# A change to a kernel

A Trainium2 kernel in raw Bass. Each change is traced through the code before it is run; then its result is given, and at the end why.

## The inputs

From the reference program:

~~~python
D_MODEL = 2048
BATCH = 1
SEQ = 256
DEPTH = 2
N_META = 16
HEAD_DIM = 64
SSM_WIDTH = D_MODEL // 2
SSM_GROUP = 16
SSM_GROUPS = SSM_WIDTH // SSM_GROUP
SSM_STATE = 64
FOX_WIDTH = D_MODEL // 4
FOX_HEADS = FOX_WIDTH // HEAD_DIM
DSA_WIDTH = D_MODEL - SSM_WIDTH - FOX_WIDTH
DSA_HEADS = DSA_WIDTH // HEAD_DIM
KV_RANK = D_MODEL // 16
IDX_HEADS = 16
IDX_DIM = 64
TOPK_MAX = 256
ROPE_THETA = 500000.0
ROT_DIM = HEAD_DIM // 4
D_FF = 11 * D_MODEL // 4
CONV_WIDTH = 3
Q_BLOCK = 128
LN_EPS = 1e-5
RMS_EPS = 1e-6
NEG_INF = -1e30
DT_MIN = 0.001
DT_MAX = 0.1
ALPHA = (2.0 * DEPTH) ** 0.25
BETA = (8.0 * DEPTH) ** -0.25
IN_SPLITS = (SSM_WIDTH, FOX_WIDTH, FOX_WIDTH, FOX_WIDTH, FOX_HEADS, DSA_WIDTH, KV_RANK,
             IDX_HEADS * IDX_DIM, IDX_DIM, IDX_HEADS)
IN_WIDTH = sum(IN_SPLITS)
SPLIT_POINTS = tuple(int(s) for s in np.cumsum(IN_SPLITS)[:-1])
GROUP_SPLIT_POINTS = (SSM_WIDTH, SSM_WIDTH + FOX_WIDTH)
kernel_name = 'hybrid_s5_fox_dsa_trunk'
~~~

The reference program's inputs, by name, type and shape:

~~~text
x: float32 [1, 256, 2048]
meta_tokens: float32 [16, 2048]
ln_in_g: float32 [2048]
ln_in_b: float32 [2048]
w_in: float32 [2, 2048, 4312]
ssm_lam_re: float32 [2, 64, 64]
ssm_lam_im: float32 [2, 64, 64]
ssm_log_dt: float32 [2, 64]
ssm_b_re: float32 [2, 64, 64, 16]
ssm_b_im: float32 [2, 64, 64, 16]
ssm_c_re: float32 [2, 64, 16, 64]
ssm_c_im: float32 [2, 64, 16, 64]
ssm_d: float32 [2, 1024]
ssm_glu_w: float32 [2, 1024, 1024]
ssm_glu_b: float32 [2, 1024]
fox_f_bias: float32 [2, 8]
kv_norm_g: float32 [2, 128]
w_kv_up: float32 [2, 128, 1024]
mix_norm_g: float32 [2, 2048]
w_out: float32 [2, 2048, 2048]
ln1_g: float32 [2, 2048]
ln1_b: float32 [2, 2048]
w_up: float32 [2, 2048, 11264]
conv_w: float32 [2, 3, 11264]
conv_b: float32 [2, 11264]
w_down: float32 [2, 5632, 2048]
ln2_g: float32 [2, 2048]
ln2_b: float32 [2, 2048]
~~~

## The kernel

This version passes the check below. Parts that the changes do not touch are left out, as marked.

~~~python
from contextlib import ExitStack
import concourse.bass as bass
import numpy as np
from concourse import mybir
F32 = mybir.dt.float32
F32R = mybir.dt.float32r
ALU = mybir.AluOpType
ACT = mybir.ActivationFunctionType
AX_X = mybir.AxisListType.X
P = 128
D_MODEL, SEQ, N_META, DEPTH = 2048, 256, 16, 2
NT = SEQ + N_META
HEAD = 64
SSM_W, GROUP, STATE = D_MODEL // 2, 16, 64
HEADS = 8
KV_RANK = 128
IDX_HEADS = 16
TOPK = min(256, SEQ // 4)
D_FF = 11 * D_MODEL // 4
ALPHA = (2.0 * DEPTH) ** 0.25
# ... lines 21 to 27 left out
DT = D_MODEL // P
FT = D_FF // P
UT = SSM_W // P
ST = SSM_W // GROUP * STATE // P
MASK_T = 96
QT = [(s, min(MASK_T, NT - s)) for s in range(0, NT, MASK_T)]
# ... lines 34 to 42 stand in the diff
def first_block(layer, phase):
    names = list(PHASES)
    return layer * BLOCKS_PER_LAYER + sum(PHASES[n][0] * PHASES[n][1] for n in names[:names.index(phase)])
def first_group(layer, phase):
    names = list(PHASES)
    return layer * GROUPS_PER_LAYER + sum(PHASES[n][0] for n in names[:names.index(phase)])
# ... lines 49 to 55 stand in the diff
CH = 4
NJ = NT // CH
PW = CH + 1
GROUPS_IN = PHASES["in"][0]
# ... lines 60 to 65 left out
IN_BLOCKS = PHASES["in"][0] * PHASES["in"][1]
CHUNKS = DT // 2
PIVOT = 3 * DT // 4
LAST_T0 = (N_META - 2, N_META)
# ... lines 70 to 77 stand in the diff
for _name, _cols in (("ident", P), ("ones", P), ("perm", P), ("rope_c", NT), ("rope_s", NT), ("time", NT),
                     ("causal", MASK_T), ("sel", 2 * HEADS), ("later", NT // 2)):
    CONST[_name] = (_at, _cols)
# ... lines 81 to 84 left out
for _name, _cols in (("ln_in_g", DT), ("ln_in_b", DT), ("ln1_g", DEPTH * DT), ("ln1_b", DEPTH * DT),
                     ("ln2_g", DEPTH * DT), ("ln2_b", DEPTH * DT), ("mix_g", DEPTH * DT),
                     ("conv", DEPTH * FT * 8), ("glu_b", DEPTH * UT),
                     ("d_skip", DEPTH * UT), ("kv_g", DEPTH), ("f_bias", DEPTH),
                     ("lam_re", DEPTH * ST), ("lam_im", DEPTH * ST), ("log_dt", DEPTH * ST)):
# ... lines 90 to 95 stand in the diff
            return ctx.enter_context(nc.semaphore(name))
        base = (nc.sbuf_base + 63) // 64 * 64
        cursor = {"at": base}
        def place(name, shape, dt=F32, at=None):
            size = 4 * int(np.prod(shape[1:]))
            where = cursor["at"] if at is None else at
            t = nc.alloc_sbuf_tensor_at(name, shape, dt, offset=where)
            if at is None:
                cursor["at"] += (size + 31) // 32 * 32
            return t, where + (size + 31) // 32 * 32
        h, _ = place("h", [P, DT, NT])
        x_lo, _ = place("x_lo", [P, DT, NT], F32R, at=base)
        raw, _ = place("raw", [P, SLOTS, KB, 2 * P])
        w_hi, _ = place("w_hi", [P, SLOTS, KB, 2 * P], F32R)
        par, _ = place("par", [P, PARAM_COLS])
        ones, _ = place("ones_p", [P, P])
        rstd, _ = place("rstd", [P, NT])
        low = cursor["at"]
        x_hi, e = place("x_hi", [P, DT, NT], F32R, at=low)
        high = e
        g_hi, e = place("g_hi", [P, FT, NT], F32R, at=high)
        g_lo, ffn_end = place("g_lo", [P, FT, NT], F32R, at=e)
# ... lines 118 to 121 left out
        w_lo, e = place("w_lo", [P, SLOTS, KB, 2 * P], F32R, at=e)
# ... lines 123 to 126 left out
        sq_first, _ = place("sq_first", [P, DT, NT], at=high)
        sq_down, e = place("sq_down", [P, DT, NT], at=w_lo_end)
        assert e <= end, (e, end)
        proj, e = place("proj", [P, 36, NT], at=high)
        kv, e = place("kv", [P, 8, NT], at=e)
# ... lines 132 to 137 stand in the diff
        ident_r, e = place("ident_r", [P, MASK_T], F32R, at=e)
        causal_r, e = place("causal_r", [P, MASK_T], F32R, at=e)
        sel_r, e = place("sel_r", [P, 2 * HEADS], F32R, at=e)
        mixer_end = e
        sq_out, _ = place("sq_out", [P, DT, NT], at=mixer_end)
# ... lines 143 to 154 left out
        y_at = (end - DT * NT * 4) // 32 * 32
        assert e <= y_at and w_lo_end <= y_at
        y_hi, e = place("y_hi", [P, DT, NT], F32R, at=y_at)
# ... lines 158 to 162 left out
        more_lo, e = place("in_lo_b", [P, SLOTS // 2, KB, 2 * P], F32R, at=e)
        in_lo.append(more_lo)
# ... lines 165 to 179 left out
        ps = ctx.enter_context(nc.psum_tensor("ps", [P, 8, 512], F32))
# ... lines 181 to 183 left out
        def rope_tile(r):
            if r < 9:
                return proj[:, IQ0 + r - 1 if r else IK, :]
            return proj[:, DQ0 + r - 9, :] if r < 13 else kv[:, r - 13, :]
        def squares_of(n):
            return (sq_down if n % 2 == 0 else sq_out) if n else sq_first
        def chunk(c):
            return slice(4 * c, 4 * c + 4) if c < PIVOT // 4 else slice(PIVOT + 2 * c - 6, PIVOT + 2 * c - 4)
# ... lines 192 to 198 stand in the diff
            o = PARAM[name][0] + at
            return par[0:rows, o:o + n]
        w_loaded = [sem(f"w_loaded{s}") for s in range(SLOTS)]
        block_used = sem("block_used")
        hi_made, in_lo_made, lo_made = sem("hi_made"), sem("in_lo_made"), sem("lo_made")
        psum_free = sem("psum_free")
# ... lines 205 to 228 left out
        ysq, ysd, ynorm, yt_mm, yt_made = (sem(n) for n in ("ysq", "ysd", "ynorm", "yt_mm", "yt_made"))
        yhi_made, ylo_made = sem("yhi_made"), sem("ylo_made")
# ... lines 231 to 236 left out
        def _(sp):
            for c in range(4):
                sp.dma_start(h[:, 4 * c:4 * c + 4, :], x[:, 4 * c:4 * c + 4, :]).then_inc(x_loaded[c], 16)
            sp.dma_start(par[:, :], params).then_inc(par_loaded, 16)
# ... lines 241 to 251 stand in the diff
                            sp.wait_ge(free, it * SLOTS + (count + b + 1))
                            sp.dma_start(raw[:, b, :, :], src).then_inc(w_loaded[b], 16)
            for c in range(4):
# ... lines 255 to 271 left out
        def _(pe):
            def products(l, phase, rhs, ready, t0=0):
                groups, blocks, body = PHASES[phase]
                b0, g0 = first_block(l, phase), first_group(l, phase)
                s0 = first_low(l, phase)
                with pe.Fori(0, groups // body) as it:
                    for g in range(body):
                        pe.wait_ge(psum_free, it * body + g0 + g + 1)
                        for b in range(blocks):
                            n = g * blocks + b
                            slot = (b0 + n) % SLOTS
                            pe.wait_ge(lo_made, it * (body * blocks) + (s0 + n + 1))
                            split_block(phase, slot, b, 2 * (g % 2), blocks * KB, rhs, ready if g == 0 else None, t0)
                        if phase != "up" and g == 2:
                            pe.wait_ge(h_summed, it * body + (PIVOT // 2 * (2 * l + (phase == "down")) + 2))
                            for k in range(2):
                                mm = pe.matmul(ps[:, 4, 0:NT], ones[:, :], hsum[:, k, :], start=k == 0, stop=k == 1)
                            mm.then_inc(pivot_made, 1)
            def split_block(phase, slot, b, bank, tiles, rhs, ready=None, t0=0):
                lo_w = w_low(phase, slot)
                for kk in range(KB):
                    k = b * KB + kk
                    if ready and k % 2 == 0:
                        pe.wait_ge(*ready(k))
                    hi, lo = (part[:, t0:NT] for part in rhs(k))
                    for j in range(2):
                        acc = ps[:, bank + j, t0:NT]
                        cols = slice(j * P, j * P + P)
                        pe.matmul(acc, lo_w[:, kk, cols], hi, start=k == 0, stop=False)
                        pe.matmul(acc, w_hi[:, slot, kk, cols], lo, start=False, stop=False)
                        mm = pe.matmul(acc, w_hi[:, slot, kk, cols], hi, start=False, stop=k == tiles - 1)
                mm.then_inc(block_used, 1)
            def x_parts(k):
                return x_hi[:, k, :], x_lo[:, k, :]
            def first_norm_sums():
                for k in range(DT):
                    if k % 4 == 0:
                        pe.wait_ge(x_loaded[k // 4], 16)
                    mm = pe.matmul(ps[:, 4, 0:NT], ones[:, :], h[:, k, :], start=k == 0, stop=k == DT - 1)
# ... lines 311 to 315 left out
            def layer_norm_sums(n):
                for g in range(PIVOT // 2, 8):
                    pe.wait_ge(centered, norm_base(n) + 4 + g - PIVOT // 2)
# ... lines 319 to 376 left out
            def in_blocks(l, g, blocks):
                if blocks[0] == 0:
                    pe.wait_ge(psum_free, first_group(l, "in") + g + 1)
                for b in blocks:
                    pe.wait_ge(in_lo_made, first_low(l, "in") + 4 * g + b + 1)
                    split_block("in", (first_block(l, "in") + 4 * g + b) % SLOTS, b, 2 * (g % 2), DT, x_parts,
                                (lambda k: (xlo_made, CHUNKS * 2 * l + k // 2 + 1)) if g == 0 else None)
            def side_products(l, step, half):
# ... lines 385 to 401 left out
                if half < len(kvs):
# ... lines 403 to 405 left out
                    if step % 2 and half:
                        pe.wait_ge(p_read, l * UT + step // 2 + 1)
                    if l * 8 + t:
# ... lines 409 to 414 stand in the diff
                ke = qs + qn
                b = slice(64 * (hd % 2), 64 * (hd % 2) + 64)
                s = ps[0:qn, S_BANKS[n % 3], 0:ke]
# ... lines 418 to 452 left out
            def transpose_values(l):
                for n in range(2 * NQ):
# ... lines 455 to 457 left out
                    for t in range(4):
                        src = proj[:, FV0 + t, ks:ks + kn] if n < NQ else kv[:, 4 + t, ks:ks + kn]
                        mm = pe.transpose(ps[0:kn, V_BANKS[n], t * P:t * P + P], src, const("ident"))
                    mm.then_inc(vt_made, 1)
            def index_scores(l, n):
# ... lines 463 to 467 left out
                pe.matmul(ps[0:qn, 4 + n % 4, 0:qs + qn], proj[b, IQ0 + j // 2, qs:qs + qn],
                          proj[b, IK, 0:qs + qn], start=True, stop=True).then_inc(idx_mm, 1)
            def gate_group(l, g):
                pe.wait_ge(psum_free, first_group(l, "glu") + g + 1)
                for b in range(2):
                    n = 2 * g + b
                    pe.wait_ge(w_loaded[n % SLOTS], ((first_block(l, "glu") + n) // SLOTS + 1) * 16)
                    for kk in range(KB):
                        for j in range(2):
                            k = b * KB + kk
                            mm = pe.matmul(ps[:, 2 * (g % 2) + j, 0:NT], raw[:, n % SLOTS, kk, j * P:j * P + P],
                                           proj[:, U0 + k, :], start=k == 0, stop=k == 7)
                    mm.then_inc(block_used, 1)
            def output_transposes(l, kind, q):
# ... lines 482 to 489 stand in the diff
                mm.then_inc(yt_mm, 1)
            pe.wait_ge(ones_made, 1)
            first_norm_sums()
            for l in range(DEPTH):
# ... lines 494 to 496 left out
                for step in range(STEPS):
                    more = step + 1 < GROUPS_IN
                    m = step // 2
                    pe.wait_ge(psum_free, first_group(l, "in") + max(step - 1, 0) + 1 + 2)
# ... lines 501 to 528 left out
                for q, (qs, qn) in enumerate(QT):
# ... lines 530 to 544 left out
                pe.wait_ge(psum_free, first_group(l, "glu") + 4 + 2)
                for n in range(UNITS + 3):
                    if n == UNITS // 2:
                        pe.wait_ge(bias_made, l + 1)
                    if n < UNITS:
                        scores(l, n)
                    if 2 <= n < UNITS + 2:
# ... lines 552 to 554 left out
                    if n == GATE_NORM:
                        pe.wait_ge(glu_summed, l + 1)
                        for j in range(2):
                            mm = pe.matmul(ps[:, 0, 0:NT], ones[:, :], gate_sq[:, 6 + j, :], start=j == 0, stop=j == 1)
# ... lines 559 to 567 stand in the diff
                products(l, "down", lambda k: (g_hi[:, k, :], g_lo[:, k, :]), lambda k: (g_made, FT * l + k + 2),
                         LAST_T0[1] if l == DEPTH - 1 else 0)
                pe.wait_ge(psum_free, first_group(l, "down") + 8 + 2)
                layer_norm_sums(ln + 1)
        @block.scalar
        def _(act):
            def cast(l, phase, n, loop=0):
                b = first_block(l, phase) + n
                slot = b % SLOTS
                act.wait_ge(w_loaded[slot], loop * (16 // SLOTS) + (b // SLOTS + 1) * 16)
                if b >= SLOTS:
                    act.wait_ge(block_used, loop + (b - SLOTS + 1))
                act.activation(w_hi[:, slot, :, :], raw[:, slot, :, :], ACT.Copy).then_inc(hi_made, 1)
            def layer_norm(n, gain, shift):
                if n == 0:
# ... lines 583 to 586 left out
                    act.activation(rstd[:, :], ps[:, 6, 0:NT], ACT.Sqrt, bias=LN_EPS, scale=1.0 / D_MODEL).then_inc(dev_made, 1)
                else:
                    pivot_square(n, 4)
                    act.wait_ge(spread_made, n)
                    act.activation(rstd[:, :], rstd[:, :], ACT.Sqrt, bias=LN_EPS).then_inc(dev_made, 1)
                for c in range(CHUNKS):
                    act.wait_ge(scaled, CHUNKS * n + c + 1)
                    for k in range(2 * c, 2 * c + 2):
                        last = act.activation(h[:, k, :], h[:, k, :], ACT.Identity, bias=param(shift[0], shift[1] + k),
                                              scale=param(gain[0], gain[1] + k))
                    last.then_inc(h_made, 1)
                    if n < 2 * DEPTH:
                        act.wait_ge(h_made, CHUNKS * n + c + 1)
                        act.activation(x_hi[:, 2 * c:2 * c + 2, :], h[:, 2 * c:2 * c + 2, :], ACT.Copy).then_inc(xhi_made, 1)
# ... lines 601 to 604 left out
            for n in range(SLOTS):
                cast(0, "in", n)
            act.wait_ge(par_loaded, 16)
            layer_norm(0, ("ln_in_g", 0), ("ln_in_b", 0))
            for l in range(DEPTH):
                ln = 2 * l + 1
                act.activation(small[:, 0, :], param("log_dt", l * ST, ST), ACT.Exp).then_inc(dt_made, 1)
                cast(l, "in", 4)
# ... lines 613 to 618 left out
                def read_group(g):
                    act.wait_ge(block_used, first_block(l, "in") + 4 * (g + 1))
                    bank = 2 * (g % 2)
                    dst, src = proj[:, 2 * g:2 * g + 2, :], ps[:, bank:bank + 2, 0:NT]
# ... lines 623 to 625 left out
                    if 2 * g == CKV:
                        for half in range(2):
                            act.activation(proj[64 * half:64 * half + 64, IK, :], ps[64:P, bank + 1, 0:NT], ACT.Copy)
                    act.activation(dst, src, ACT.Copy).then_inc(psum_free, 1)
# ... lines 630 to 645 left out
                def read_kernel(m):
                    act.wait_ge(k_mm, l * UT + m + 1)
                    for e in range(4):
                        rows = slice(32 * e, 32 * e + 32)
                        last = act.activation(kexp[rows, :, e, :], ps[rows, 6, 0:P].rearrange("p (k q) -> p k q", k=CH), ACT.Copy)
                    last.then_inc(kexp_made, 1)
# ... lines 652 to 659 left out
                for step in range(STEPS):
# ... lines 661 to 664 left out
                    if step == MS_STEP + 1:
                        act.wait_ge(ckv_ms, l + 1)
                        act.activation(rstd[:, :], ps[:, 7, 0:NT], ACT.Sqrt, bias=RMS_EPS, scale=1.0 / KV_RANK).then_inc(ckv_sd, 1)
# ... lines 668 to 695 left out
                def gate_out(g):
                    if g < 4:
                        act.wait_ge(block_used, first_block(l, "glu") + 2 * (g + 1))
                        for j in range(2):
                            sg = act.activation(yssm[:, 2 * g + j, :], ps[:, 2 * (g % 2) + j, 0:NT], ACT.Sigmoid,
                                                bias=param("glu_b", l * UT + 2 * g + j))
                        sg.then_inc(psum_free, 1)
                    if g:
                        act.wait_ge(glu_made, 4 * l + g)
                        act.activation(gate_sq[:, 2 * g - 2:2 * g, :], yssm[:, 2 * g - 2:2 * g, :], ACT.Square).then_inc(glu_sq, 1)
# ... lines 706 to 715 left out
                def output_squares(kind, q):
                    n = 6 * l + NQ * kind + q
                    qn = QT[q][1]
                    act.wait_ge(o_read, l * UNITS + (kind + 1) * UNITS // 2 - (NQ - 1 - q))
# ... lines 720 to 730 left out
                def high_part(c):
                    if c < 2:
                        act.wait_ge(ymul, 2 * l + c + 1)
                    else:
                        act.wait_ge(yt_made, 6 * l + NQ * (c - 1))
                    src = yssm[:, 4 * c:4 * c + 4, :] if c < 2 else proj[:, 4 * c - 8:4 * c - 4, :]
                    act.activation(y_hi[:, 4 * c:4 * c + 4, :], src, ACT.Copy).then_inc(yhi_made, 1)
                for n in range(UNITS + 3):
                    if n < UNITS:
                        qs, qn = QT[n % NQ]
                        act.wait_ge(max_made, l * UNITS + n + 1)
                        if n >= 3:
                            act.wait_ge(ptr_made, l * UNITS + n - 2)
# ... lines 744 to 746 left out
                    if n >= 3:
# ... lines 748 to 750 left out
                        act.wait_ge(den_made, l * UNITS + m + 1)
                        act.wait_ge(o_made, l * UNITS + m + 1)
                        act.activation(y_tok[0:qn, kind, q, hd * HEAD:(hd + 1) * HEAD], ps[0:qn, 7, 0:HEAD], ACT.Copy,
                                       scale=stat[0:qn, 2, m % 4:m % 4 + 1]).then_inc(o_read, 1)
# ... lines 755 to 762 stand in the diff
                        output_deviations(0)
                    if n == FOX_NORM + 13:
                        high_part(2)
                    if n >= UNITS:
                        output_squares(1, n - UNITS)
                output_deviations(1)
                for n in range(SLOTS - 1):
                    cast(l, "out", n)
                high_part(3)
                cast(l, "out", SLOTS - 1)
                for n in range(SLOTS, PHASES["out"][0] * PHASES["out"][1]):
                    cast(l, "out", n)
                for c in range(4):
                    pivot_square(ln, c)
                for n in range(4):
                    cast(l, "up", n)
                layer_norm(ln, ("ln1_g", l * DT), ("ln1_b", l * DT))
                def convolve(g, odd, i=0):
                    n = FT * l + g
# ... lines 782 to 788 left out
                    act.wait_ge(block_used, i * 4 + (first_block(l, "up") + 4 * (g + 1)))
# ... lines 790 to 792 left out
                    act.wait_ge(psum_free, i + (first_group(l, "up") + g + 3))
# ... lines 794 to 796 left out
                with act.Fori(0, FT - 2, 2) as i:
                    for e in range(2):
                        for n in range(4):
                            cast(l, "up", 4 * (e + 1) + n, loop=i * 4)
                        convolve(e, e, i)
                for n in range(4):
                    cast(l, "up", 4 * (FT - 1) + n)
                convolve(FT - 2, 0)
                for n in range(4):
                    cast(l, "down", n)
                convolve(FT - 1, 1)
                blocks = PHASES["down"][1]
                for n in range(4, 8 * blocks):
                    cast(l, "down", n)
                    if 7 * blocks + 4 <= n < 7 * blocks + 8:
                        pivot_square(ln + 1, n - 7 * blocks - 4)
                if l + 1 < DEPTH:
                    for n in range(SLOTS):
                        cast(l + 1, "in", n)
                layer_norm(ln + 1, ("ln2_g", l * DT), ("ln2_b", l * DT))
        @block.vector
        def _(dve):
            steps = {"n": 0}
            def mark(ins):
                steps["n"] += 1
                ins.then_inc(dve_step, 1)
                return steps["n"]
# ... lines 824 to 827 left out
            def low_part(l, phase, n, loop=0):
                b = first_block(l, phase) + n
                slot = b % SLOTS
                dve.wait_ge(hi_made, loop + (first_split(l, phase) + n + 1))
                dve.tensor_tensor(w_low(phase, slot), raw[:, slot, :, :], w_hi[:, slot, :, :].bitcast(F32),
                                  ALU.subtract).then_inc(in_lo_made if phase == "in" else lo_made, 1)
            def first_norm_stats():
                dve.wait_ge(mean_made, 1)
                for c in range(4):
                    h4 = h[:, 4 * c:4 * c + 4, :]
                    dve.scalar_tensor_tensor(out=h4, in0=spread(ps[:, 4, 0:NT], 4), scalar=-1.0 / D_MODEL, in1=h4,
                                             op0=ALU.mult, op1=ALU.add).then_inc(centered, 1)
                for c in range(1, 4):
# ... lines 841 to 843 left out
                    mark(dve.tensor_tensor(sq_first[:, 0:4, :], sq_first[:, 0:4, :], sq_first[:, 4 * c:4 * c + 4, :], ALU.add))
                after()
                dve.tensor_tensor(sq_first[:, 0:2, :], sq_first[:, 0:2, :], sq_first[:, 2:4, :], ALU.add).then_inc(sq_summed, 1)
            def take_pivot(n, c):
# ... lines 848 to 850 left out
                dve.scalar_tensor_tensor(out=h[:, t, :], in0=spread(ps[:, 4, 0:NT], t.stop - t.start), scalar=-1.0 / (P * PIVOT),
                                         in1=h[:, t, :], op0=ALU.mult, op1=ALU.add).then_inc(centered, 1)
            def fold_squares(n, c):
# ... lines 854 to 857 left out
                if c < 3:
                    mark(dve.tensor_tensor(sq[:, 0:4, :], sq[:, 0:4, :], sq[:, 4 * c:4 * c + 4, :], ALU.add))
                else:
                    mark(dve.tensor_tensor(sq[:, 0:2, :], sq[:, 0:2, :], sq[:, 2:4, :], ALU.add))
                    after()
                    dve.tensor_tensor(sq[:, 0:2, :], sq[:, 0:2, :], sq[:, PIVOT:PIVOT + 2, :], ALU.add).then_inc(sq_summed, 1)
            def layer_norm(n, low_parts=None):
                if n:
                    take_pivot(n, 4)
                    if low_parts:
                        low_part(*low_parts, 0)
# ... lines 869 to 874 left out
                    def unshift(c):
                        h4 = h[:, 4 * c:4 * c + 4, :]
                        return mark(dve.tensor_tensor(h4, h4, spread(shift, 4), ALU.add))
# ... lines 878 to 880 left out
                    dve.scalar_tensor_tensor(out=rstd[:, :], in0=ps[:, 6, 0:NT], scalar=1.0 / D_MODEL, in1=shift_sq,
                                             op0=ALU.mult, op1=ALU.subtract).then_inc(spread_made, 1)
                    if low_parts:
                        low_part(*low_parts, 1)
# ... lines 885 to 887 left out
                mark(dve.reciprocal(rstd[:, :], rstd[:, :]))
                after()
                for c in range(CHUNKS + 2):
                    if c < CHUNKS:
                        if n and c % 2 == 0:
                            after(unshifted[c // 2])
                        h2 = h[:, 2 * c:2 * c + 2, :]
                        dve.tensor_tensor(h2, h2, spread(rstd[:, :], 2), ALU.mult).then_inc(scaled, 1)
                    if n and c in (0, 2, 4):
                        unshifted.append(unshift(c // 2 + 1))
                    if low_parts and c in ((3, 5) if n else (1, 3, 5, 7)):
                        low_part(*low_parts, c // 2 + (1 if n else 0))
                    if c >= 2 and n < 2 * DEPTH:
                        dve.wait_ge(xhi_made, CHUNKS * n + c - 1)
                        t = slice(2 * c - 4, 2 * c - 2)
                        dve.tensor_tensor(x_lo[:, t, :], h[:, t, :], x_hi[:, t, :].bitcast(F32),
# ... lines 904 to 918 stand in the diff
                        dve.wait_ge(pivot_made, 2 * (2 * l + (phase == "down")) + 1)
                    if g == 0:
                        dve.tensor_copy(hsum[:, :, :], h2).then_inc(h_summed, 1)
                    else:
                        dve.wait_ge(h_summed, n)
                        dve.tensor_tensor(hsum[:, :, :], hsum[:, :, :], h2, ALU.add).then_inc(h_summed, 1)
            def turns_of(l, m):
# ... lines 926 to 933 left out
                mark(dve.tensor_scalar(turns[:, 1, :, :], turns[:, 0, :, :], ROUND, ROUND, ALU.add, ALU.subtract))
# ... lines 935 to 940 left out
            def input_terms(m):
# ... lines 942 to 945 left out
                for c in range(2):
                    last = dve.tensor_tensor(two[:, 4 * c:4 * c + 4, :, :], tripled(b_st[:, m, 1 - c, :, :], CH, 2),
                                             tripled(im[:, c, :, :], GROUP, 3), ALU.mult)
                mark(last)
            def input_powers(l, m):
# ... lines 951 to 955 left out
                for half in range(2):
                    rows = slice(64 * half, 64 * half + 64)
                    last = dve.tensor_tensor(
                        abp[rows, :, :, :, GROUP * half:GROUP * half + GROUP].rearrange("p s c e q -> p (c e) s q"),
                        terms[rows, 0, :, 0:CH, :], terms[rows, 1, :, 0:CH, :], ALU.subtract)
                last.then_inc(abp_made, 1)
            def output_terms(l, m):
# ... lines 963 to 965 left out
                for c in range(2):
                    last = dve.tensor_tensor(terms[:, 1, 4 * c:4 * c + 4, :, :], tripled(c_st[:, m, 1 - c, :, :], PW, 2),
                                             tripled(a_im[:, m, c, :, :], GROUP, 3), ALU.mult)
                mark(last)
            def output_powers(l, m):
# ... lines 971 to 974 left out
                for half in range(2):
                    rows = slice(64 * half, 64 * half + 64)
                    last = dve.tensor_tensor(
                        cap[rows, m % 2, :, :, :, GROUP * half:GROUP * half + GROUP].rearrange("p c e k q -> p (c e) k q"),
                        terms[rows, 0, :, :, :], terms[rows, 1, :, :, :], ALU.add)
                last.then_inc(cap_made, 1)
            def kernel_skip(l, m):
                n = l * UT + m
                dve.wait_ge(kexp_made, n + 1)
                dve.scalar_tensor_tensor(out=kexp[:, 0, :, :], in0=const("ident").rearrange("p (e q) -> p e q", e=4),
                                         scalar=param("d_skip", n), in1=kexp[:, 0, :, :], op0=ALU.mult, op1=ALU.add).then_inc(skip_made, 1)
# ... lines 986 to 1004 left out
            def make_states(l, m):
# ... lines 1006 to 1009 left out
                dve.tensor_tensor(states[:, :, :, :], t1, t2, ALU.add).then_inc(s_made, 1)
            dve.memset(rstd[:, :], 0.0).then_inc(psum_free, 2)
            dve.wait_ge(par_loaded, 16)
            layer_norm(0, (0, "in"))
            for l in range(DEPTH):
# ... lines 1015 to 1084 left out
                def rope(r):
# ... lines 1086 to 1089 left out
                    dve.tensor_tensor(rope_tile(r), rope_tile(r), side[:, 0, :], ALU.add).then_inc(roped, 1)
                def side_work(step, half):
# ... lines 1092 to 1096 left out
                    if step == MS_STEP and half == 0:
                        dve.wait_ge(psum_free, first_group(l, "in") + CKV // 2 + 1 + 2)
# ... lines 1099 to 1162 left out
                for q, (qs, qn) in enumerate(QT):
                    last = dve.tensor_scalar(iw_tok[0:qn, q, 0:24], ps[0:qn, 6, 32 * q:32 * q + 24], IDX_HEADS ** -0.5, None,
                                             ALU.mult)
                last.then_inc(iw_made, 1)
                dve.wait_ge(iw_made, l + 1)
                def gate_apply(g):
                    dve.wait_ge(psum_free, first_group(l, "glu") + g + 3)
                    y2 = yssm[:, 2 * g:2 * g + 2, :]
                    dve.tensor_tensor(y2, y2, proj[:, U0 + 2 * g:U0 + 2 * g + 2, :], ALU.mult).then_inc(glu_made, 1)
                for n in range(IDX_HEADS * NQ):
                    j, q = n // NQ, n % NQ
                    qs, qn = QT[q]
                    acc = work[0:qn, 0, q, 0:qs + qn]
                    src, wt = relu[0:qn, n % 4, 0:qs + qn], iw_tok[0:qn, q, 8 + j:9 + j]
                    dve.wait_ge(idx_relu, l * 48 + n + 1)
                    if j == 0:
                        dve.tensor_scalar(acc, src, wt, None, ALU.mult).then_inc(idx_used, 1)
                    else:
                        dve.wait_ge(idx_used, l * 48 + n - 2)
                        dve.scalar_tensor_tensor(out=acc, in0=src, scalar=wt, in1=acc, op0=ALU.mult,
                                                 op1=ALU.add).then_inc(idx_used, 1)
# ... lines 1184 to 1198 left out
                def sparse_bias():
                    for q, (qs, qn) in enumerate(QT):
# ... lines 1201 to 1203 left out
                    for q, (qs, qn) in enumerate(QT):
# ... lines 1205 to 1207 left out
                        last = dve.scalar_tensor_tensor(out=dsa_bias[0:qn, q, qs:qs + qn], in0=work[0:qn, 1, q, qs:qs + qn],
                                                        scalar=-NEG, in1=const("causal", qn, qn), op0=ALU.mult, op1=ALU.add)
                    last.then_inc(bias_made, 1)
# ... lines 1211 to 1218 left out
                def output_read(kind, q):
# ... lines 1220 to 1222 left out
                    for t in range(4):
                        last = dve.tensor_scalar(proj[:, 4 * kind + t, qs:qs + qn], ps[:, Y_BANKS[n], t * MASK_T:t * MASK_T + qn],
                                                 param("mix_g", l * DT + UT + 4 * kind + t), None, ALU.mult)
                        if t == 3:
                            last.then_inc(yt_made, 1)
                def low_y(c):
                    dve.wait_ge(yhi_made, 4 * l + c + 1)
                    src = yssm[:, 4 * c:4 * c + 4, :] if c < 2 else proj[:, 4 * c - 8:4 * c - 4, :]
                    dve.tensor_tensor(y_lo[c // 2][:, 4 * (c % 2):4 * (c % 2) + 4, :], src, y_hi[:, 4 * c:4 * c + 4, :].bitcast(F32),
                                      ALU.subtract).then_inc(ylo_made, 1)
                for n in range(UNITS + 2):
                    if n < UNITS:
                        qs, qn = QT[n % NQ]
                        dve.wait_ge(score_made, l * UNITS + n + 1)
# ... lines 1237 to 1240 left out
                    if n >= 2:
# ... lines 1242 to 1244 left out
                        dve.wait_ge(ptr_made, l * UNITS + m + 1)
                        if m >= 2:
                            dve.wait_ge(o_made, l * UNITS + m - 1)
# ... lines 1248 to 1251 left out
                    if n == 1:
                        dve.wait_ge(glu_sq, 4 * (l + 1))
                        mark(dve.tensor_tensor(gate_sq[:, 4:8, :], gate_sq[:, 4:8, :], gate_sq[:, 0:4, :], ALU.add))
                        after()
                        dve.tensor_tensor(gate_sq[:, 6:8, :], gate_sq[:, 6:8, :], gate_sq[:, 4:6, :], ALU.add).then_inc(glu_summed, 1)
                    if n % 3 == 2 and n // 3 < TOPK // 8:
                        top_scores(n // 3)
                    if n == 3 * (TOPK // 8) - 1:
                        sparse_bias()
                    if n == GATE_NORM + 3:
# ... lines 1262 to 1281 stand in the diff
                low_part(l, "out", 0)
                low_part(l, "out", 1)
                for q in range(NQ):
                    output_read(1, q)
# ... lines 1286 to 1296 stand in the diff
                for c in range(1, 4):
                    fold_squares(ln, c)
                residual(l, "out", 7)
                layer_norm(ln, (l, "up"))
                def convolve(g, odd, i=0):
                    n = FT * l + g
                    cv = conv[:, odd, :, :]
                    dve.wait_ge(conv_a, i * 2 + 2 * n + 2)
                    for tap in (1, 2):
                        if tap == 2:
                            dve.wait_ge(conv1_made, i * 2 + 2 * n + 2)
                        for j in range(2):
                            last = dve.scalar_tensor_tensor(
                                out=cv[:, j, tap:NT], in0=ps[:, 2 * odd + j, 0:NT - tap],
                                scalar=cpar[:, odd, 2 + 2 * tap + j:3 + 2 * tap + j], in1=cv[:, j, tap:NT],
                                op0=ALU.mult, op1=ALU.add)
                            if tap == 1:
                                last.then_inc(conv1_made, 1)
                    last.then_inc(psum_free, 1)
# ... lines 1316 to 1324 left out
                with dve.Fori(0, FT - 2, 2) as i:
                    for e in range(2):
                        for n in range(4):
                            low_part(l, "up", 4 * (e + 1) + n, loop=i * 4)
                        convolve(e, e, i)
                for n in range(4):
                    low_part(l, "up", 4 * (FT - 1) + n)
                convolve(FT - 2, 0)
                for n in range(4):
                    low_part(l, "down", n)
                convolve(FT - 1, 1)
                blocks = PHASES["down"][1]
                for g in range(8):
                    for n in range(4, blocks + 4):
                        if g * blocks + n < 8 * blocks:
                            low_part(l, "down", g * blocks + n)
# ... lines 1341 to 1344 left out
                    residual(l, "down", g)
# ... lines 1346 to 1349 left out
def blocks_of(w):
    k, m = w.shape
    return w.reshape(k // (KB * P), KB, P, m // (2 * P), 2 * P).transpose(3, 0, 2, 1, 4).reshape(-1, P, KB * 2 * P)
# ... lines 1353 to 1355 left out
        at, n = CONST[name]
# ... lines 1357 to 1381 left out
def lay_out(i):
    z = np.zeros
    x = feature_major(np.concatenate([i["meta_tokens"], i["x"][0]], 0))
    stream = []
    for l in range(DEPTH):
        w = i["w_in"][l]
        at = np.cumsum([0, 1024, 512, 512, 512, 8, 512, 128, 1024, 64, 16])
        u, fq, fk, fv, ff, dq, ckv, iq, ik, iw = (w[:, at[n]:at[n + 1]] for n in range(10))
# ... lines 1390 to 1396 stand in the diff
    def put(name, a):
        o, n = PARAM[name]
        params[:a.shape[0], o:o + n] = a
    def tiles(a):
        return a.reshape(-1, P).T
    for name, key in (("ln_in_g", "ln_in_g"), ("ln_in_b", "ln_in_b"), ("ln1_g", "ln1_g"), ("ln1_b", "ln1_b"),
                      ("ln2_g", "ln2_g"), ("ln2_b", "ln2_b"), ("mix_g", "mix_norm_g"), ("glu_b", "ssm_glu_b"),
# ... lines 1404 to 1407 left out
    put("conv", taps.reshape(DEPTH, 4, 2, FT, P).transpose(4, 0, 3, 1, 2).reshape(P, -1))
# ... lines 1409 to 1416 left out
    return {"x": np.ascontiguousarray(x), "stream": np.concatenate(stream, 0), "consts": constants(), "params": params,
            "ssm_b": b, "ssm_c": c, "w_kv": np.ascontiguousarray(i["w_kv_up"])}
def kernel(**inputs):
# ... lines 1420 to 1424 left out
    out = nc.dram_tensor("out", (P, DT, NT), F32, kind="ExternalOutput").ap()
# ... lines 1426 to 1429 left out
~~~

## The check

Each version is built for the chip and then run in the instruction-level simulator with its race detector on. The run must end, and the outputs must be finite and agree with the reference within bounds. A version can fail by a data race, a semaphore race, a deadlock, NaN or inf, wrong values, a read of memory that it has not written, or a refusal by the build. The simulator fills memory that was never written with NaN and refuses most reads of bytes that still belong to an earlier tile.

## Change 1, to the kernel above

~~~diff
--- before.py
+++ after.py
@@ -34,9 +34,9 @@
 NQ = len(QT)
 KB = 4
 SLOTS = 4
-PHASES = {"in": (17, DT // KB, 1), "glu": (4, UT // KB, 4), "out": (8, DT // KB, 4),
-          "up": (FT, DT // KB, 2), "down": (8, FT // KB, 4)}
-SPLIT = ("in", "out", "up", "down")
+PHASES = {"in": (17, DT // KB, 1), "glu": (4, UT // KB, 4), "gated": (8, UT // KB, 4),
+          "out": (8, UT // KB, 4), "up": (FT, DT // KB, 2), "down": (8, FT // KB, 4)}
+SPLIT = ("in", "gated", "out", "up", "down")
 BLOCKS_PER_LAYER = sum(g * b for g, b, _ in PHASES.values())
 GROUPS_PER_LAYER = sum(g for g, _, _ in PHASES.values())
 SPLIT_PER_LAYER = sum(PHASES[p][0] * PHASES[p][1] for p in SPLIT)
@@ -49,7 +49,7 @@
 def first_split(layer, phase):
     return layer * SPLIT_PER_LAYER + sum(PHASES[n][0] * PHASES[n][1] for n in SPLIT[:SPLIT.index(phase)])
 def first_low(layer, phase):
-    mine = ("in",) if phase == "in" else ("out", "up", "down")
+    mine = ("in",) if phase == "in" else ("gated", "out", "up", "down")
     size = {p: PHASES[p][0] * PHASES[p][1] for p in mine}
     return layer * sum(size.values()) + sum(size[p] for p in mine[:mine.index(phase)])
 U0, CKV, FFIW, IQ0, DQ0, FK0, FV0, FQ0, IK, PADT = 0, 8, 9, 10, 18, 22, 26, 30, 34, 35
@@ -70,8 +70,9 @@
 UNITS = 2 * HEADS * NQ
 S_BANKS = (4, 5, 3)
 V_BANKS = (4, 5, 3, 0, 1, 7)
-Y_BANKS = (1, 2, 1, 4, 5, 6)
+Y_BANKS = (2, 2, 2, 4, 5, 6)
 GATE_NORM = 3
+GATED_FROM = 14
 FOX_NORM = UNITS // 2 + 3
 CONST = {}
 _at = 0
@@ -90,6 +91,8 @@
     PARAM[_name] = (_at, _cols)
     _at += _cols
 PARAM_COLS = _at
+def gated_blocks(n):
+    return [j for j in range(16) if j * (UNITS - 1 - GATED_FROM) // 16 == n - GATED_FROM]
 def hybrid_trunk(nc, x, stream, consts, params, ssm_b, ssm_c, w_kv, out):
     with ExitStack() as ctx:
         def sem(name):
@@ -132,6 +135,8 @@
         y_lo = [place("gated_lo", [P, UT, NT], F32R, at=e)[0], place("attended_lo", [P, UT, NT], F32R, at=high)[0]]
         in_lo = [place("in_lo_a", [P, SLOTS // 2, KB, 2 * P], F32R, at=e)[0]]
         yssm, e = place("yssm", [P, UT, NT], at=e)
+        gated_w = [place(f"gated_w{b}", [P, KB, 2 * P], F32R, at=a)[0] for b, a in enumerate(
+            (high + 4 * NT * IQ0, high + 4 * NT * IQ0 + 4 * KB * 2 * P, high + 4 * NT * FV0, e))]
         wkv, e = place("wkv", [P, 1024], at=e)
         cst, e = place("cst", [P, CONST_COLS], at=e)
         small, e = place("small", [P, 20, ST], at=e)
@@ -192,7 +197,9 @@
         def norm_base(n):
             return 5 * n - 1 if n else 0
         def w_low(phase, slot):
-            return in_lo[slot // 2][:, slot % 2, :, :] if phase == "in" else w_lo[:, slot, :, :]
+            if phase == "in":
+                return in_lo[slot // 2][:, slot % 2, :, :]
+            return gated_w[slot][:, :, :] if phase == "gated" else w_lo[:, slot, :, :]
         def rope_bank(r):
             return 2 if r == ROPES - 1 else 7
         def param(name, at, n=1, rows=P):
@@ -241,11 +248,11 @@
             for b in range(SLOTS):
                 sp.dma_start(raw[:, b, :, :], stream[b].rearrange("p (k m) -> p k m", k=KB)).then_inc(w_loaded[b], 16)
             for l in range(DEPTH):
-                mixer, gates, ffn = (first_block(l, p) + SLOTS for p in ("in", "glu", "out"))
+                mixer, gates, ffn = (first_block(l, p) + SLOTS for p in ("in", "glu", "gated"))
                 end_at = min(first_block(l + 1, "in") + SLOTS, DEPTH * BLOCKS_PER_LAYER)
                 for first, last, free, count in ((mixer, gates, in_lo_made, first_low(l, "in")),
                                                  (gates, ffn, block_used, gates - SLOTS),
-                                                 (ffn, end_at, lo_made, first_low(l, "out"))):
+                                                 (ffn, end_at, lo_made, first_low(l, "gated"))):
                     with sp.Fori(0, (last - first) // SLOTS) as it:
                         for b in range(SLOTS):
                             src = stream[bass.ds(it * SLOTS + (first + b), 1), :, :].rearrange("a p (k m) -> p (a k) m", k=KB)
@@ -409,6 +416,13 @@
                         pe.wait_ge(kv_made, l * 8 + t)
                     pe.matmul(ps[:, 7, 0:NT], wkv[:, t * P:(t + 1) * P], proj[:, PADT, :],
                               start=True, stop=True).then_inc(kv_mm, 1)
+            def gated_block(l, n):
+                g, b = n // 2, n % 2
+                if b == 0:
+                    pe.wait_ge(psum_free, first_group(l, "gated") + g + 2)
+                pe.wait_ge(lo_made, first_low(l, "gated") + n + 1)
+                split_block("gated", (first_block(l, "gated") + n) % SLOTS, b, 0, UT, lambda k: (y_hi[:, k, :], y_lo[0][:, k, :]),
+                            (lambda k: (ylo_made, 4 * l + k // 4 + 1)) if n < 2 else None)
             def scores(l, n):
                 kind, hd, q = n // (HEADS * NQ), n // NQ % HEADS, n % NQ
                 qs, qn = QT[q]
@@ -482,8 +496,8 @@
                 n = kind * NQ + q
                 qs, qn = QT[q]
                 pe.wait_ge(ynorm, 6 * l + n + 1)
-                if n == 2:
-                    pe.wait_ge(yt_made, 6 * l + 1)
+                if n in (1, 2):
+                    pe.wait_ge(yt_made, 6 * l + n)
                 for t in range(4):
                     mm = pe.transpose(ps[:, Y_BANKS[n], t * MASK_T:t * MASK_T + qn],
                                       y_tok[0:qn, kind, q, t * P:t * P + P], const("ident", qn, qn))
@@ -559,9 +573,12 @@
                         mm.then_inc(glu_ms, 1)
                     if FOX_NORM + 8 <= n < FOX_NORM + 11:
                         output_transposes(l, 0, n - FOX_NORM - 8)
+                    for j in gated_blocks(n):
+                        gated_block(l, j)
                 for q in range(NQ):
                     output_transposes(l, 1, q)
-                products(l, "out", lambda k: (y_hi[:, k, :], y_lo[k // UT][:, k % UT, :]), lambda k: (ylo_made, 4 * l + k // 4 + 1))
+                pe.wait_ge(psum_free, first_group(l, "out") + 2)
+                products(l, "out", lambda k: (y_hi[:, UT + k, :], y_lo[1][:, k, :]), lambda k: (ylo_made, 4 * l + k // 4 + 3))
                 pe.wait_ge(psum_free, first_group(l, "out") + 8 + 2)
                 layer_norm_sums(ln)
                 products(l, "up", x_parts, lambda k: (xlo_made, CHUNKS * ln + k // 2 + 1), LAST_T0[0] if l == DEPTH - 1 else 0)
@@ -755,8 +772,10 @@
                     if n == GATE_NORM + 2:
                         act.wait_ge(glu_ms, l + 1)
                         act.activation(rstd[:, :], ps[:, 0, 0:NT], ACT.Sqrt, bias=RMS_EPS, scale=1.0 / SSM_W).then_inc(glu_sd, 1)
-                    if n in (GATE_NORM + 9, GATE_NORM + 13):
-                        high_part((n - GATE_NORM - 9) // 4)
+                    if n in (GATE_NORM + 6, GATE_NORM + 8):
+                        high_part((n - GATE_NORM - 6) // 2)
+                    for j in gated_blocks(n + 2):
+                        cast(l, "gated", j)
                     if FOX_NORM <= n < FOX_NORM + NQ:
                         output_squares(0, n - FOX_NORM)
                     if n == FOX_NORM + 4:
@@ -904,15 +923,19 @@
                                           ALU.subtract).then_inc(xlo_made, 1)
             def residual(l, phase, g):
                 blocks = PHASES[phase][1]
+                bank = 0 if phase == "gated" else 2 * (g % 2)
                 dve.wait_ge(block_used, first_block(l, phase) + blocks * (g + 1))
-                h2 = h[:, 2 * g:2 * g + 2, :]
-                dve.scalar_tensor_tensor(out=h2, in0=x_lo[:, 2 * g:2 * g + 2, :].bitcast(F32), scalar=ALPHA,
-                                         in1=ps[:, 2 * (g % 2):2 * (g % 2) + 2, 0:NT],
-                                         op0=ALU.mult, op1=ALU.add).then_inc(psum_free, 1)
-                dve.wait_ge(psum_free, first_group(l, phase) + g + 3)
-                mark(dve.scalar_tensor_tensor(out=h2, in0=x_hi[:, 2 * g:2 * g + 2, :].bitcast(F32), scalar=ALPHA, in1=h2,
-                                              op0=ALU.mult, op1=ALU.add))
-                if g < PIVOT // 2:
+                h2, acc = h[:, 2 * g:2 * g + 2, :], ps[:, bank:bank + 2, 0:NT]
+                if phase == "out":
+                    dve.tensor_tensor(h2, h2, acc, ALU.add).then_inc(psum_free, 1)
+                    dve.wait_ge(psum_free, first_group(l, phase) + g + 3)
+                else:
+                    dve.scalar_tensor_tensor(out=h2, in0=x_lo[:, 2 * g:2 * g + 2, :].bitcast(F32), scalar=ALPHA,
+                                             in1=acc, op0=ALU.mult, op1=ALU.add).then_inc(psum_free, 1)
+                    dve.wait_ge(psum_free, first_group(l, phase) + g + 3)
+                    mark(dve.scalar_tensor_tensor(out=h2, in0=x_hi[:, 2 * g:2 * g + 2, :].bitcast(F32), scalar=ALPHA, in1=h2,
+                                                  op0=ALU.mult, op1=ALU.add))
+                if g < PIVOT // 2 and phase != "gated":
                     after()
                     n = PIVOT // 2 * (2 * l + (phase == "down")) + g
                     if g == 2:
@@ -1262,20 +1285,26 @@
                         dve.wait_ge(glu_sd, l + 1)
                         mark(dve.reciprocal(rstd[:, :], rstd[:, :]))
                         after()
-                    if GATE_NORM + 4 <= n < GATE_NORM + 12:
-                        k = n - GATE_NORM - 4
-                        last = dve.scalar_tensor_tensor(out=yssm[:, k, :], in0=yssm[:, k, :], scalar=param("mix_g", l * DT + k),
-                                                        in1=rstd[:, :], op0=ALU.mult, op1=ALU.mult)
+                    if GATE_NORM + 4 <= n < GATE_NORM + 8:
+                        for k in range(2 * (n - GATE_NORM - 4), 2 * (n - GATE_NORM - 4) + 2):
+                            last = dve.scalar_tensor_tensor(out=yssm[:, k, :], in0=yssm[:, k, :], scalar=param("mix_g", l * DT + k),
+                                                            in1=rstd[:, :], op0=ALU.mult, op1=ALU.mult)
                         if k % 4 == 3:
                             last.then_inc(ymul, 1)
-                    if n in (GATE_NORM + 13, GATE_NORM + 17):
-                        low_y((n - GATE_NORM - 13) // 4)
+                    if n in (GATE_NORM + 8, GATE_NORM + 10):
+                        low_y((n - GATE_NORM - 8) // 2)
+                    for j in gated_blocks(n + 1):
+                        low_part(l, "gated", j)
+                    for j in gated_blocks(n - 1):
+                        if j % 2:
+                            residual(l, "gated", j // 2)
                     if FOX_NORM + 6 <= n < FOX_NORM + 9:
                         output_scale(0, n - FOX_NORM - 6)
                     if FOX_NORM + 9 <= n < FOX_NORM + 12:
                         output_read(0, n - FOX_NORM - 9)
                     if n == FOX_NORM + 15:
                         low_y(2)
+                residual(l, "gated", 7)
                 for q in range(NQ):
                     output_scale(1, q)
                 dve.wait_ge(ynorm, 6 * (l + 1))
@@ -1286,11 +1315,11 @@
                 low_part(l, "out", 2)
                 low_y(3)
                 low_part(l, "out", 3)
-                for g in range(8):
-                    for n in range(4):
-                        if g:
-                            low_part(l, "out", 4 * g + n)
-                    if g:
+                for g in range(1, 9):
+                    for n in range(2):
+                        if g < 7:
+                            low_part(l, "out", 2 * g + 2 + n)
+                    if g < 8:
                         residual(l, "out", g - 1)
                 for c in range(4):
                     take_pivot(ln, c)
@@ -1390,7 +1419,8 @@
         pad = z((D_MODEL, 64 - 24), np.float32)
         stream.append(blocks_of(np.concatenate([u, ckv, ff, iw, pad, ik, iq, dq, fk, fv, fq], 1)))
         stream.append(blocks_of(i["ssm_glu_w"][l]))
-        stream.append(blocks_of(i["w_out"][l]))
+        stream.append(blocks_of(i["w_out"][l][:SSM_W]))
+        stream.append(blocks_of(i["w_out"][l][SSM_W:]))
         stream.append(blocks_of(i["w_up"][l].reshape(D_MODEL, 2, FT, P).transpose(0, 2, 1, 3).reshape(D_MODEL, -1)))
         stream.append(blocks_of(i["w_down"][l]))
     params = z((P, PARAM_COLS), np.float32)
~~~

### Trace

1. The hunks in order.
   - PHASES and SPLIT: `out` (8 groups of 4 blocks) becomes `gated` and `out`, 8 groups of `UT // KB` = 2 blocks each. `first_low` gains `gated`.
   - Constants: `Y_BANKS` becomes (2, 2, 2, 4, 5, 6); `GATED_FROM = 14`; `gated_blocks(n)` is new.
   - SBUF: `gated_w` puts four low-weight slots in proj at IQ0 and FV0 and at the end of yssm. `w_low` selects them.
   - SP: the third refill range starts at `gated`.
   - PE: `gated_block` writes banks 0 and 1; transposes of n = 1 and 2 wait on `yt_made`; `out` keeps only the second half of K.
   - ACT: `high_part` comes earlier and `gated` casts are added.
   - DVE: `residual` gets a gated form (overwrites) and an out form (adds); norm multiplies, `low_y`, low parts and residuals move; `residual(l, "gated", 7)` is added after the unit loop; the out loop is rebuilt.
   - Host: `w_out` is streamed in two halves.

2. Stream and phase counts. K rows 0..1023 give 8 column groups of 2 blocks, so 16 blocks, and the second half gives 16 more: the old 32. SP refills from `first_block("gated") + 4` and counts `lo_made` from `first_low(l, "gated")`. Totals agree.

3. `gated_w` space. IQ has 8 tiles of 1088 bytes = 8704, and two slots of 4096 take 8192. FV has 4 tiles = 4352, and one slot takes 4096. The fourth slot covers wkv, 1024 floats = 4096 bytes. Does layer 1 reload wkv before its `kv_mm`? The loading lines are left out, so this stays undecided.

4. The schedule. UNITS = 2·8·3 = 48, so `gated_blocks` solves `j * 33 // 16 == n - 14`. For j = 0, 1, 2 this gives n = 14, 16, 18; j = 8 gives 30; j = 15 gives 495 // 16 = 30, so n = 44. PE runs block j at that n, ACT casts two earlier (12, 14, ... 42), and DVE makes the low part one earlier (13, 15, ... 43). All lie inside their loops, so every block has its cast, low part and product once.

5. Operand readiness. `high_part` for halves 0 and 1 is at ACT n = 9 and 11; `ymul` comes at DVE n = 8 and 10; `low_y` is at DVE n = 11 and 13. At n = 13 `low_y(1)` stands before `low_part(gated, 0)`. PE block 0 at n = 14 waits `ylo_made` 4l+1, and block 1 waits 4l+2 through `k // 4`. Block 2 and later skip the wait, but PE has passed both by then.

6. Gated PSUM. Group g waits `psum_free >= first_group + g + 2`, which with the initial 2 means that g gated groups are released. Banks 0 and 1 are single-buffered and that count is exact. Bank 0's earlier use, the GLU mean at n = 3, is read at ACT n = 5 and `glu_sd` precedes the multiplies that feed `ylo_made`. Y bank 2 is reused only after `yt_made` 6l+n, which the new waits cover.

7. How often does the gated residual run? The loop has `for j in gated_blocks(n - 1): if j % 2: residual(l, "gated", j // 2)`. Odd j: j = 1 at n = 17 gives group 0; j = 7 (n = 28) at 29 gives group 3; j = 13 (n = 40) at 41 gives group 6; j = 15 (n = 44) at 45 gives group 7. The DVE loop is `range(UNITS + 2)`, last n = 49, so n = 45 is reached. All eight groups run in the loop. Then `residual(l, "gated", 7)` runs a ninth time.

8. Is the repeat harmless because it overwrites? `h` is the first `place`, at `base`, and `x_lo` is placed `at=base` with the same shape, so they share bytes. The first call turns `x_lo[:, 14:16]` into the finished residual. The second call reads that as `x_lo`, multiplies by ALPHA, adds the bank again and then adds ALPHA·x_hi. Tiles 14 and 15 of h become wrong on every schedule.

9. Ordering inside the repeat. After group 7 in the loop, `psum_free` is `first_group("gated") + 2 + 8` = +10. The repeat's first `scalar_tensor_tensor` writes h2 and would raise it to +11. Its next line waits `first_group + 7 + 3` = +10, already met. The second `scalar_tensor_tensor` then reads h2 through `in1` with nothing waiting for the write just before it on the same Vector queue. The Trainium skill's Vector engine page says that the drain between ops does not make a same-engine read-after-write safe and a semaphore is needed. This pair is unordered on every schedule.

10. The surplus increment lasts into `out`. Before any out release the count is `first_group("out") + 3` instead of +2. PE's group 2, which writes banks 0 and 1 again, waits `psum_free >= first_group + 3`: met with no release. Its blocks 4 and 5 get low parts at g = 1 of the DVE loop, ahead of `residual(l, "out", 0)`, which reads banks 0 and 1. So PE may write those banks while DVE reads them, where the PSUM page reports `PSUM_COLLISION`. The guard in the out residual, +g+3, is likewise met before its own add completes, while `hsum` then reads h2.

11. Remaining places. Does the surplus cause a hang? It only loosens `>=` waits, so it does not. The out loop makes low parts 4..15 for g = 1..6, with 0..3 made before it: 16 in all. Residuals 0..7 all run as written: `if g < 8` covers 0..6; group 7 is left to `residual(l, "out", 7)` after the folds. The operands of the new out add, SBUF plus one PSUM tensor, are legal for Vector.

12. Weighing. The ninth gated residual brings an unordered read-after-write on h at its second instruction, then early reuse of banks 0 and 1, then wrong values. The first is met earliest and does not depend on timing; the value error would show only in the final comparison. The forecast is a data race at the repeated `residual(l, "gated", 7)`, with the loose `psum_free` counts in `out` as a second one.

Verdict before the run: it fails with a data race (chance of passing: 4 in 100).

### Result

The version read memory that it had not written, or went out of bounds.

~~~text
RuntimeError: Attempt to read data for sbuf tensor x_lo_50 (id: 7) accessed memory that's potentially conflicting with
  - h_49 (line 105, 
~~~

## Trying a fix

Steps 7 and 8 found this. The read of `x_lo_50` (id 7) is the first operand of the ninth gated residual, and `h_49`, to which line 105 belongs, now owns those bytes. The message is cut there. The repair must run group 7 once, so the call after the loop goes.

~~~diff
--- before.py
+++ after.py
@@ -1305,5 +1305,4 @@
                     if n == FOX_NORM + 15:
                         low_y(2)
-                residual(l, "gated", 7)
                 for q in range(NQ):
                     output_scale(1, q)
~~~

With eight gated residuals, each pair of `x_lo` tiles is read once before `h` takes its bytes, and `psum_free` enters `out` at `first_group + 2`, so the bank guards of step 10 are exact again. `out` still has 16 low parts and 8 residuals. The main risk is `gated_w` slot 3 over `wkv`, whose layer 1 reload stands in left-out lines; a smaller one is the earlier timing of `y_hi`. Success is likelier than not. Chance of passing: 77 in 100.

The patched version passed the check.

The run confirms that removing the second call is enough for the check, which also reports no fault for `wkv` or for the earlier `y_hi`; the patched version was not run on a chip. The patch cures the fault and gives up nothing: all eight gated groups still run inside the unit loop, with no wait added. The out loop's trip at g = 8 does nothing and can stay. Why the `wkv` reload and the earlier writes to `y_hi` are safe stays in left-out lines.

## Why change 1 failed

The check's own rule decides the case: most reads of bytes that belong to another tensor are refused, this one among them, whatever the values. Before the change each group of `out` had one residual, seven in the loop over g and group 7 after the folds, so `x_lo` was always read before `h` took its bytes. By the code, a chip would be harmed too (not run), since a finished residual would be scaled and added to again.

The trace in hindsight. Steps 7 and 8 found the repeated call and the shared bytes. The arithmetic of step 8 is what the code would do on a chip, but the step did not apply the check's rule to "The second call reads that as `x_lo`". The check refuses most reads of bytes that belong to another tile, and the two `place` lines make two tensors of those bytes.

Step 12 also misordered the events. It ranked the read-after-write at the repeat's second instruction first, while the refused read stands in the repeat's first instruction. The value error is not left to "the final comparison" either, because the read that would cause it is refused.

Steps 9 and 10 hold: the repeat's own pair is unordered, and the surplus `psum_free` increment loosens the waits in `out`. The run stopped before either hazard could show. The patched version has neither, because the extra call and its increment are gone.

To carry over. When a loop is rescheduled and a tail call is added after it, compute the loop's last trip to see whether it already makes that call. If the call overwrites an operand's bytes under another tensor's name, this checker refuses most such second reads before any wrong value or later race.
